# Sparse attention prompt value products moved from fp32 to split float32r (hi/lo) operands, with new buffers and handshakes

A Trainium2 kernel in raw Bass, reviewed for correctness before it was run.

## The reference

~~~python
import jax, jax.numpy as jnp
from jax import lax
import numpy as np
D_MODEL = 2048
BATCH = 1
SEQ = 256
DEPTH = 1
DEC_BATCH = 1
DEC_SEQ = 64
PAST_LEN = 256
CHUNK = 64
M_HEADS = 8
M_DK = 128
M_DV = 128
F_BIAS = 3.0
A_HEADS = 8
A_KV = 2
A_DH = 128
I_HEADS = 8
I_DH = 64
TOPK_MAX = 256
Q_BLOCK = 128
N_MEM = 256
C_HEADS = 4
C_DH = 256
N_BRANCH = 3
BRANCH_W = 1024
D_FF = 5632
CONV_W = 3
ROPE_THETA = 500000.0
ROPE_FRAC = 4
EPS = 1e-6
NEG = -1e30
IN_SPLITS = (M_HEADS * M_DK, M_HEADS * M_DK, M_HEADS * M_DV, M_HEADS * M_DV, M_HEADS, M_HEADS,
             A_HEADS * A_DH, A_KV * A_DH, A_KV * A_DH, I_HEADS * I_DH, I_DH, I_HEADS,
             C_HEADS * C_DH, N_BRANCH * D_MODEL)
IN_WIDTH = sum(IN_SPLITS)
kernel_name = "hybrid_mlstm_dsa_memxattn_convffn_step"
def rmsnorm(x, g):
    x32 = x.astype(jnp.float32)
    y = x32 * lax.rsqrt(jnp.mean(x32 * x32, axis=-1, keepdims=True) + EPS)
    return (y * g.astype(jnp.float32)).astype(x.dtype)
def partial_rope(x, pos):
    d = x.shape[-1]
    r = d // ROPE_FRAC
    half = r // 2
    inv = ROPE_THETA ** (-jnp.arange(half, dtype=jnp.float32) * 2.0 / r)
    ang = pos.astype(jnp.float32)[:, None] * inv[None, :]
    cos = jnp.cos(ang)[None, :, None, :]
    sin = jnp.sin(ang)[None, :, None, :]
    x32 = x.astype(jnp.float32)
    x1 = x32[..., :half]
    x2 = x32[..., half:r]
    out = jnp.concatenate([x1 * cos - x2 * sin, x2 * cos + x1 * sin, x32[..., r:]], axis=-1)
    return out.astype(x.dtype)
def split_in(p):
    outs = []
    off = 0
    for w in IN_SPLITS:
        outs.append(p[..., off:off + w])
        off += w
    return outs
def mlstm_chunk(carry, xs):
    C, n, m = carry
    q, k, v, ig, lf = xs
    L = q.shape[1]
    b = jnp.cumsum(lf, axis=1).transpose(0, 2, 1)
    igT = ig.transpose(0, 2, 1)
    causal = jnp.tril(jnp.ones((L, L), dtype=bool))
    logD = jnp.where(causal, b[..., :, None] - b[..., None, :] + igT[..., None, :], -jnp.inf)
    m_inter = b + m[..., None]
    m_t = jnp.maximum(m_inter, jnp.max(logD, axis=-1))
    D = jnp.exp(logD - m_t[..., None])
    inter = jnp.exp(m_inter - m_t)
    S = jnp.einsum('bthd,bshd->bhts', q, k) * D
    num = (jnp.einsum('bhts,bshv->bthv', S, v)
           + jnp.einsum('bhvd,bthd->bthv', C, q) * inter.transpose(0, 2, 1)[..., None])
    den = jnp.sum(S, axis=-1) + inter * jnp.einsum('bhd,bthd->bht', n, q)
    h = num / jnp.maximum(jnp.abs(den), jnp.exp(-m_t)).transpose(0, 2, 1)[..., None]
    m_new = m_t[..., -1]
    w_s = jnp.exp(b[..., -1:] - b + igT - m_new[..., None])
    decay = jnp.exp(b[..., -1] + m - m_new)
    C_new = decay[..., None, None] * C + jnp.einsum('bhs,bshv,bshd->bhvd', w_s, v, k)
    n_new = decay[..., None] * n + jnp.einsum('bhs,bshd->bhd', w_s, k)
    return (C_new, n_new, m_new), h
def mlstm_scan(q, k, v, ig, lf, state):
    B, T = q.shape[:2]
    L = min(T, CHUNK)
    nc = T // L
    def to_chunks(a):
        return jnp.moveaxis(a.reshape((B, nc, L) + a.shape[2:]), 1, 0)
    state, h = lax.scan(mlstm_chunk, state, (to_chunks(q), to_chunks(k), to_chunks(v),
                                              to_chunks(ig), to_chunks(lf)))
    h = jnp.moveaxis(h, 0, 1).reshape(B, T, M_HEADS * M_DV)
    return h, state
def dsa_block(q, qi, wi, qpos, k_all, v_all, ki_all, topk):
    f32 = jnp.float32
    B, Q = q.shape[:2]
    S = k_all.shape[1]
    chunk_end = (qpos // CHUNK + 1) * CHUNK
    admissible = jnp.arange(S)[None, :] < chunk_end[:, None]
    logits = jnp.einsum('bqhd,bsd->bqhs', qi.astype(f32), ki_all.astype(f32)) * (I_DH ** -0.5)
    score = jnp.einsum('bqhs,bqh->bqs', jax.nn.relu(logits), wi.astype(f32)) * (I_HEADS ** -0.5)
    score = jnp.where(admissible[None], score, NEG)
    _, idx = lax.top_k(score, topk)
    valid = idx < chunk_end[None, :, None]
    gather = jax.vmap(lambda a, i: a[i])
    k_sel = gather(k_all, idx)
    v_sel = gather(v_all, idx)
    qg = q.reshape(B, Q, A_KV, A_HEADS // A_KV, A_DH)
    s = jnp.einsum('bqjgd,bqnjd->bqjgn', qg, k_sel).astype(f32) * (A_DH ** -0.5)
    s = jnp.where(valid[:, :, None, None, :], s, NEG)
    p = jax.nn.softmax(s, axis=-1).astype(v_sel.dtype)
    o = jnp.einsum('bqjgn,bqnjd->bqjgd', p, v_sel)
    return o.reshape(B, Q, A_HEADS * A_DH)
def dsa_attention(q, qi, wi, pos, k_all, v_all, ki_all, topk):
    B, T = q.shape[:2]
    qb = min(T, Q_BLOCK)
    nb = T // qb
    def blocks(a):
        return jnp.moveaxis(a.reshape((B, nb, qb) + a.shape[2:]), 1, 0)
    def one(args):
        bq, bqi, bwi, bpos = args
        return dsa_block(bq, bqi, bwi, bpos, k_all, v_all, ki_all, topk)
    out = lax.map(one, (blocks(q), blocks(qi), blocks(wi), pos.reshape(nb, qb)))
    return jnp.moveaxis(out, 0, 1).reshape(B, T, A_HEADS * A_DH)
def mem_attend(cq, mem_k, mem_v):
    B, T = cq.shape[:2]
    s = jnp.einsum('bthd,bmhd->bhtm', cq, mem_k).astype(jnp.float32) * (C_DH ** -0.5)
    p = jax.nn.softmax(s, axis=-1).astype(mem_v.dtype)
    return jnp.einsum('bhtm,bmhd->bthd', p, mem_v).reshape(B, T, C_HEADS * C_DH)
def mixer(x, pos, past, mstate, mem_k, mem_v, topk, g_mix, w_in, b_ig, b_fg, w_branch, w_out):
    f32 = jnp.float32
    B, T, _ = x.shape
    xn = rmsnorm(x, g_mix)
    (mq, mk, mv, mo, mi, mf, aq, ak, av, iq, ik, iw, cq, gt) = split_in(xn @ w_in)
    q = mq.reshape(B, T, M_HEADS, M_DK).astype(f32)
    k = mk.reshape(B, T, M_HEADS, M_DK).astype(f32) * (M_DK ** -0.5)
    v = mv.reshape(B, T, M_HEADS, M_DV).astype(f32)
    ig = mi.astype(f32) + b_ig.astype(f32)
    lf = jax.nn.log_sigmoid(mf.astype(f32) + b_fg.astype(f32))
    h, new_mstate = mlstm_scan(q, k, v, ig, lf, mstate)
    branch_a = (h * jax.nn.sigmoid(mo.astype(f32))).astype(x.dtype)
    qa = partial_rope(aq.reshape(B, T, A_HEADS, A_DH), pos)
    k_new = partial_rope(ak.reshape(B, T, A_KV, A_DH), pos)
    v_new = av.reshape(B, T, A_KV, A_DH)
    qi = partial_rope(iq.reshape(B, T, I_HEADS, I_DH), pos)
    ki_new = partial_rope(ik.reshape(B, T, 1, I_DH), pos)[:, :, 0]
    if past is None:
        k_all, v_all, ki_all = k_new, v_new, ki_new
    else:
        pk, pv, pki = past
        k_all = jnp.concatenate([pk, k_new.astype(pk.dtype)], axis=1)
        v_all = jnp.concatenate([pv, v_new.astype(pv.dtype)], axis=1)
        ki_all = jnp.concatenate([pki, ki_new.astype(pki.dtype)], axis=1)
    branch_b = dsa_attention(qa, qi, iw, pos, k_all, v_all, ki_all, topk).astype(x.dtype)
    branch_c = mem_attend(cq.reshape(B, T, C_HEADS, C_DH), mem_k, mem_v).astype(x.dtype)
    branches = jnp.stack([branch_a, branch_b, branch_c], axis=2)
    proj = jnp.einsum('btnc,ncd->btnd', branches, w_branch)
    gates = jax.nn.sigmoid(gt.reshape(B, T, N_BRANCH, D_MODEL))
    merged = jnp.sum(gates * proj, axis=2)
    return merged @ w_out, (k_new, v_new, ki_new), new_mstate
def conv_ffn(x, conv_prev, g_ffn, w_up, conv_w, conv_b, w_down):
    T = x.shape[1]
    u = rmsnorm(x, g_ffn) @ w_up
    ext = jnp.concatenate([conv_prev.astype(u.dtype), u], axis=1)
    c = conv_b + ext[:, 0:T] * conv_w[0]
    for j in range(1, CONV_W):
        c = c + ext[:, j:j + T] * conv_w[j]
    gate, val = jnp.split(c, 2, axis=-1)
    y = (jax.nn.silu(gate) * val) @ w_down
    return y, ext[:, -(CONV_W - 1):]
def setup_inputs(seed: int = 0) -> dict:
    key = jax.random.key(seed)
    ks = jax.random.split(key, 28)
    f32 = jnp.float32
    def nrm(k, shape, scale=1.0):
        return jax.random.normal(k, shape, f32) * scale
    F2 = 2 * D_FF
    return {
        "x_prompt": nrm(ks[0], (BATCH, SEQ, D_MODEL)),
        "x_sample": nrm(ks[1], (DEC_BATCH, DEC_SEQ, D_MODEL)),
        "mem_prompt": nrm(ks[2], (BATCH, N_MEM, D_MODEL)),
        "cache_dsa_k": nrm(ks[3], (DEPTH, DEC_BATCH, PAST_LEN, A_KV, A_DH)),
        "cache_dsa_v": nrm(ks[4], (DEPTH, DEC_BATCH, PAST_LEN, A_KV, A_DH)),
        "cache_dsa_kidx": nrm(ks[5], (DEPTH, DEC_BATCH, PAST_LEN, I_DH)),
        "state_mlstm_C": nrm(ks[6], (DEPTH, DEC_BATCH, M_HEADS, M_DV, M_DK), M_DK ** -0.5),
        "state_mlstm_n": nrm(ks[7], (DEPTH, DEC_BATCH, M_HEADS, M_DK), M_DK ** -0.5),
        "state_mlstm_m": nrm(ks[8], (DEPTH, DEC_BATCH, M_HEADS)),
        "state_ffn_conv": nrm(ks[9], (DEPTH, DEC_BATCH, CONV_W - 1, F2)),
        "cache_mem_k": nrm(ks[10], (DEPTH, DEC_BATCH, N_MEM, C_HEADS, C_DH)),
        "cache_mem_v": nrm(ks[11], (DEPTH, DEC_BATCH, N_MEM, C_HEADS, C_DH)),
        "g_mix": 1.0 + nrm(ks[12], (DEPTH, D_MODEL), 0.05),
        "w_in": nrm(ks[13], (DEPTH, D_MODEL, IN_WIDTH), D_MODEL ** -0.5),
        "b_igate": nrm(ks[14], (DEPTH, M_HEADS), 0.1),
        "b_fgate": F_BIAS + nrm(ks[15], (DEPTH, M_HEADS), 0.5),
        "w_branch": nrm(ks[16], (DEPTH, N_BRANCH, BRANCH_W, D_MODEL), BRANCH_W ** -0.5),
        "w_out": nrm(ks[17], (DEPTH, D_MODEL, D_MODEL), D_MODEL ** -0.5),
        "g_mem": 1.0 + nrm(ks[18], (DEPTH, D_MODEL), 0.05),
        "w_mem_kv": nrm(ks[19], (DEPTH, D_MODEL, 2 * C_HEADS * C_DH), D_MODEL ** -0.5),
        "g_ffn": 1.0 + nrm(ks[20], (DEPTH, D_MODEL), 0.05),
        "w_up": nrm(ks[21], (DEPTH, D_MODEL, F2), D_MODEL ** -0.5),
        "conv_w": nrm(ks[22], (DEPTH, CONV_W, F2), CONV_W ** -0.5),
        "conv_b": nrm(ks[23], (DEPTH, F2), 0.02),
        "w_down": nrm(ks[24], (DEPTH, D_FF, D_MODEL), D_FF ** -0.5),
        "g_final": 1.0 + nrm(ks[25], (D_MODEL,), 0.05),
    }
def reference(x_prompt, x_sample, mem_prompt, cache_dsa_k, cache_dsa_v, cache_dsa_kidx,
              state_mlstm_C, state_mlstm_n, state_mlstm_m, state_ffn_conv, cache_mem_k, cache_mem_v,
              g_mix, w_in, b_igate, b_fgate, w_branch, w_out, g_mem, w_mem_kv, g_ffn, w_up,
              conv_w, conv_b, w_down, g_final):
    f32 = jnp.float32
    B, T = x_prompt.shape[:2]
    DB, DT = x_sample.shape[:2]
    P = cache_dsa_k.shape[2]
    pos_p = jnp.arange(T, dtype=jnp.int32)
    pos_s = P + jnp.arange(DT, dtype=jnp.int32)
    topk_p = min(TOPK_MAX, T // 4)
    topk_s = min(TOPK_MAX, (P + DT) // 4)
    xp, xs = x_prompt, x_sample
    pk, pv, pki, pC, pn, pm, pconv, pmk, pmv = [], [], [], [], [], [], [], [], []
    sk, sv, ski, sC, sn, sm, sconv = [], [], [], [], [], [], []
    for l in range(DEPTH):
        lw = (g_mix[l], w_in[l], b_igate[l], b_fgate[l], w_branch[l], w_out[l])
        mkv = rmsnorm(mem_prompt, g_mem[l]) @ w_mem_kv[l]
        mk_p = mkv[..., :C_HEADS * C_DH].reshape(B, N_MEM, C_HEADS, C_DH)
        mv_p = mkv[..., C_HEADS * C_DH:].reshape(B, N_MEM, C_HEADS, C_DH)
        zero_state = (jnp.zeros((B, M_HEADS, M_DV, M_DK), f32), jnp.zeros((B, M_HEADS, M_DK), f32),
                      jnp.zeros((B, M_HEADS), f32))
        a, (k_p, v_p, ki_p), (C_p, n_p, m_p) = mixer(xp, pos_p, None, zero_state, mk_p, mv_p, topk_p, *lw)
        xp = xp + a
        zero_conv = jnp.zeros((B, CONV_W - 1, 2 * D_FF), xp.dtype)
        f, conv_p = conv_ffn(xp, zero_conv, g_ffn[l], w_up[l], conv_w[l], conv_b[l], w_down[l])
        xp = xp + f
        pk.append(k_p); pv.append(v_p); pki.append(ki_p)
        pC.append(C_p.astype(x_prompt.dtype)); pn.append(n_p.astype(x_prompt.dtype)); pm.append(m_p.astype(x_prompt.dtype))
        pconv.append(conv_p); pmk.append(mk_p); pmv.append(mv_p)
        mstate = (state_mlstm_C[l].astype(f32), state_mlstm_n[l].astype(f32), state_mlstm_m[l].astype(f32))
        past = (cache_dsa_k[l], cache_dsa_v[l], cache_dsa_kidx[l])
        a, (k_s, v_s, ki_s), (C_s, n_s, m_s) = mixer(xs, pos_s, past, mstate, cache_mem_k[l], cache_mem_v[l], topk_s, *lw)
        xs = xs + a
        f, conv_s = conv_ffn(xs, state_ffn_conv[l], g_ffn[l], w_up[l], conv_w[l], conv_b[l], w_down[l])
        xs = xs + f
        sk.append(k_s); sv.append(v_s); ski.append(ki_s)
        sC.append(C_s.astype(x_sample.dtype)); sn.append(n_s.astype(x_sample.dtype)); sm.append(m_s.astype(x_sample.dtype))
        sconv.append(conv_s)
    y_prompt = rmsnorm(xp, g_final)
    y_sample = rmsnorm(xs, g_final)
    return (y_prompt, y_sample,
            jnp.stack(pk), jnp.stack(pv), jnp.stack(pki), jnp.stack(pC), jnp.stack(pn), jnp.stack(pm),
            jnp.stack(pconv), jnp.stack(pmk), jnp.stack(pmv),
            jnp.stack(sk), jnp.stack(sv), jnp.stack(ski), jnp.stack(sC), jnp.stack(sn), jnp.stack(sm),
            jnp.stack(sconv))
_drawn_inputs = setup_inputs
def setup_inputs(seed=0):
    import zlib
    import numpy as np
    out = dict(_drawn_inputs(seed))
    spreads = {}
    factors = {'conv_b': 4.487}
    for name, (base, spread) in spreads.items():
        noise = np.random.default_rng([zlib.crc32(name.encode()), seed]).standard_normal(out[name].shape)
        drawn = base * np.exp(spread * noise) if base else spread * noise
        out[name] = __import__('jax').numpy.asarray(drawn.astype(out[name].dtype))
    for name, factor in factors.items():
        out[name] = (out[name] * factor).astype(out[name].dtype)
    return out
~~~

## The kernel before

This version passed the check below.

Parts that the change does not touch are left out, as marked.

~~~python
from contextlib import ExitStack, contextmanager
import numpy as np
import concourse.bass as bass
from concourse import mybir
F32 = mybir.dt.float32
F32R = mybir.dt.float32r
ACT = mybir.ActivationFunctionType
ALU = mybir.AluOpType
AX = mybir.AxisListType
ds = bass.ds
P = 128
D = 2048
TP, TS = 256, 64
T = TP + TS
PAST = 256
SS = PAST + TS
CH = 64
NCH = T // CH
KT = D // P
MH, AH, IH, CHD = 8, 8, 8, 4
NMEM = 256
FF = 5632
FT = FF // P
GROUPS = 4
GT = FT // GROUPS
EPS = 1e-6
NEG = -1e30
TAKEN = -3e38
TOPK_P, TOPK_S = TP // 4, SS // 4
O_MQ, O_MK, O_MV, O_MO = 0, 1024, 2048, 3072
O_IF = 4096
O_AQ = O_IF + 16
O_AK = O_AQ + 1024
O_AV = O_AK + 256
O_IQ = O_AV + 256
O_IKW = O_IQ + 512
O_CQ = O_IKW + 72
O_G = O_CQ + 1024
WIN = O_G + 3 * D
RING = 4
UK = 8
LEAD = 2
U_C, T_C = 0, 0
U_B, T_B = U_C + CHD * 12, T_C + CHD * 3
U_A, T_A = U_B + 18, T_B + 9
U_Q, T_Q = U_A + MH * 8, T_A + MH * 4
U_G, T_G = U_Q + AH * 2, T_Q + AH
U_O, T_O = U_G + KT * 9, T_G + KT * 6
U_F, T_F = U_O + KT * 2, T_O + KT
UF_G, TF_G = GT * 4 + KT * 2, GT * 2 + KT
UNITS = U_F + GROUPS * UF_G
T_END = T_F + GROUPS * TF_G
X_ROWS = (P, P, TS)
KEYS = P + TP
Y_BATCHES = ((0, 0), (0, 1), (1, 0), (1, 1), (2, 0), (2, 1), (0, 2), (0, 3), (1, 2), (1, 3))
X_0, X_2, X_4, X_E = 0, TP, KEYS, KEYS + CH
X_I = X_E
XW = X_I + CH
BRANCHES = (0, 2, 1)
KV_UNITS = [u for n in range(4) for u in (("k", 0, n), ("v", 0, 2 * n), ("k", 1, n), ("v", 0, 2 * n + 1))]
KV_UNITS += [("k", 2, n) for n in range(4)] + [("v", 1, n) for n in range(8)] + [("k", 3, n) for n in range(4)]
KV_LAST = {(kind, h): j for j, (kind, h, n) in enumerate(KV_UNITS)}
U_CQ, T_CQ = len(KV_UNITS), CHD
MEM_SUM, MEM_ROW, X_SUM, X_ROW = 12, 14, 19, 21
WARM = 24
C_SLOTS = {2: (("scores", 0),), 3: (("probs", 0),), 4: (("values", 0), ("scores", 1)), 5: (("probs", 1),),
           6: (("values", 1), ("scores", 2)), 7: (("probs", 2),), 8: (("values", 2), ("scores", 3)), 9: (("probs", 3),),
           10: (("values", 3),)}
C_V_SPLITS = {2: 0, 3: 1, 5: 2, 7: 3}
C_ID, C_ONE, C_TRI = 0, 128, 256
C_COS128, C_SIN128, C_COS64, C_SIN64 = (384 + n * T for n in range(4))
C_ADM = 384 + 4 * T
CW = C_ADM + KEYS
C_FIRST = 384
# ... lines 75 to 135 left out
def layer(nc, a, o):
    with ExitStack() as ctx:
        BASE = (nc.sbuf_base + 63) // 64 * 64
        END = nc.sbuf_usable_end - BASE
        R_RING = 0
        R_XN = R_RING + 3 * RING * UK * P * 4
        R_BC = R_XN + 2 * KT * T * 4
        R_BA = R_BC + 2 * 8 * T * 4
        R_BB = R_BA + 2 * 8 * T * 4
        R_K = R_BB + 2 * 8 * T * 4
        R_S = R_K + CW * 4
        R_W = R_S + 4224
        def at(name, off, shape, dt=F32):
            size = int(np.prod(shape)) * 4
            assert off + size <= END, name
            return nc.alloc_sbuf_tensor_at(name, [P] + shape, dt, offset=BASE + off)
        class Region:
            def __init__(self, off, end):
                self.off, self.end = off, end
            def __call__(self, name, shape, dt=F32):
# ... lines 156 to 166 left out
        K = at("shape_consts", R_K, [CW])
# ... lines 168 to 175 left out
        WE = END
# ... lines 177 to 192 left out
        diag = sums_at("inverse_diagonal", [T])
        zeros = at("zeros", R_BC, [3, P], F32R)
        mboth = at("mem_hi_lo", R_BA, [2, KT, NMEM], F32R)
        mhi, mlo = mboth[:, 0, :, :], mboth[:, 1, :, :]
        ckT = wc("cache_mem_kT", [2, NMEM])
# ... lines 198 to 201 left out
        R_WB = R_W + 29632
# ... lines 203 to 209 left out
        kTp = wb("kT_prompt", [2, TP])
        vnp = wb("v_prompt", [2, 256])
        vns = wb("v_new", [256])
        iw = wb("index_weights", [3, IH])
        acol = wb("ig_minus_b_cols", [3, MH])
        msk = wb("mask_bias", [KEYS + SS])
        rb = Region(R_BB, R_K)
        iqT = rb("index_qT", [4, T + CH])
        ki2 = rb("index_kT", [T])
        kis = rb("index_kT_sample", [SS])
        c_p = at("c_probs", rb.off, [3, NMEM])
        rlp = rb("relu_prompt", [2, KEYS])
        c_pThi = at("c_probsT_hi", rb.off, [2, TP], F32R)
        c_pTs = at("c_probsT_sample", rb.off + 2 * TP * 4, [2, TS])
        rls = rb("relu_sample", [2, SS])
        xr = rb("gate_rows", [2, XW])
        ra = Region(R_BA, R_BB)
        kfhi, kflo = (at("mem_k_" + n, R_BA + i * CHD * 2 * NMEM * 4, [CHD, 2, NMEM], F32R) for i, n in enumerate(("hi", "lo")))
        vraw = ra("vT_raw", [2, T])
        ifw = ra("if_iw_raw", [T])
# ... lines 230 to 232 left out
        mrow, arow, zrow = ra("m_rows", [T + CH]), ra("ig_minus_b", [T + CH]), ra("zeros", [T])
        assert ra.off <= R_BB - 2 * TP * 4
        c_pTlo = at("c_probsT_lo", R_BB - 2 * TP * 4, [2, TP], F32R)
        wa = Region(R_W, R_WB)
        a_all = wa("a_features", [2, 4 * TP + 4 * P])
        DE = wa("decays", [2, KEYS])
# ... lines 239 to 244 left out
        SD = wa("scores_decayed", [KEYS + P])
# ... lines 246 to 250 left out
        def a_prompt(e, n):
            return a_all[:, e, n * TP:n * TP + TP]
        def a_sample(i, n):
            return a_all[:, i % 2, 4 * TP + n * P:4 * TP + n * P + P]
        def a_stored(h):
            return 64 * (h // 2) + (64 if h % 2 else 16)
        wp = Region(wb.off, WE)
        qp = wp("q_prompt", [2, 2, TP])
        qs = wp("q_sample", [2, 2, TS])
        qsh = wp("q_swapped", [T])
        wq = Region(R_W, R_W + 4 * 4 * T)
        pp = wq("probs_prompt", [2, KEYS])
        ps = wq("probs_sample", [3 * P])
        q_st = wq("q_stats", [3, 5])
        wt = Region(R_W + 2 * 4 * 4 * (T + CH), R_W + 2 * 4 * 4 * (T + CH) + 4 * (2 * KEYS + 3 * P))
        pTp = wt("probsT_prompt", [2, KEYS])
        pTs = wt("probsT_sample", [3 * P])
        wg = Region(R_W, WE)
        mghi = wg("merged_hi", [KT, T], F32R)
        mglo = wg("merged_lo", [KT, T], F32R)
        kg = Region(R_K + C_COS128 * 4, R_S)
        th = kg("gate_tanh", [3, T])
        acc = kg("merged_sum", [T])
        gtmp = wg("merged_tmp", [T])
        hT = at("hT", R_BC, [KT, T])
        h2_all = at("h_square", R_K + C_COS128 * 4, [3 * P])
        h2 = h2_all[:, 0:T]
        hacc = at("h_square_sum", R_K + (C_COS128 + 3 * P) * 4, [3 * P])
        wf = Region(R_W, WE)
        yhi = wf("y_hi", [GT, T], F32R)
        ylo = wf("y_lo", [GT, T], F32R)
        E2 = T + 4
        ext = wf("u_ext", [2, E2])
# ... lines 284 to 286 left out
        fnv = wf("ffn_norm_var", [3, T])
        hg = at("h_scaled", R_BA, [KT, TP])
        hgs = at("h_scaled_sample", R_BA + KT * TP * 4, [KT, TS])
        ytok = at("y_tokens", R_XN, [3, D])
        gates = nc.dram_tensor("gate_scratch", (MH, 2, XW), F32, kind="Internal").ap()
        psum = [ctx.enter_context(nc.psum_tensor(f"bank{n}", [P, 512], F32)) for n in range(8)]
        G, M = psum[0:2], psum[2:8]
        y_banks = M[0:5] + G
        K_BANKS = ((M[4], M[5]), (M[2], M[3]), (M[0],), (M[4], M[5]))
        def sem(name):
            return ctx.enter_context(nc.semaphore(name))
# ... lines 298 to 317 left out
        c_kh, c_kl, c_vh, c_vl, c_qh, c_ql = (sem("c_" + n) for n in ("k_hi", "k_lo", "v_hi", "v_lo", "q_hi", "q_lo"))
        c_sc, c_nm, c_exp, c_pn, c_pt, c_pTa, c_pTd, c_pv, c_hi, c_lo = (sem("c_" + n) for n in (
            "scores", "negmax", "exp", "probs", "transposes", "pT_act", "pT_dve", "values", "hi", "lo"))
        b_vx, b_gx, b_v, b_if, b_iw, b_sw, b_rp, b_kio, b_vo = (
            sem("b_" + n) for n in ("v_transposed", "gates_transposed", "v_tokens", "if_rows",
                                    "index_w", "swapped", "roped", "k_out", "v_out"))
        i_lg, i_relu, i_acc, i_key = (sem("i_" + n) for n in ("logits", "relu", "score", "sample_keys"))
        g_0, g_f8, g_l, g_a, g_X, g_xo, g_mo = (sem("g_" + n) for n in ("zeros", "f_rows", "ln", "ig_minus_b", "rows",
                                                                         "rows_out", "m_out"))
        a_dm, a_De, a_s0, a_vn, a_sd, a_tok, a_s1, a_dn, a_hn, a_hT, a_co, a_cn, a_ga, a_hi, a_lo, a_out = (
            sem("a_" + n) for n in ("masked", "decays", "scores", "v_tokens", "decayed", "values", "states", "denominators",
                                    "h_tokens", "h_turned", "C_prompt", "C_sample", "gated", "hi", "lo", "C_out"))
        g_e = sem("g_exp_minus_m")
        a_de, a_ds = [sem(f"a_rows_in{e}") for e in range(2)], sem("a_pair_in")
        a_tri = sem("a_pair_mask")
        r_own, q_sw, q_rope, q_sc, q_nm, q_exp, q_pn, q_pt, q_pT, q_pv, q_hi, q_lo = (
            sem("q_" + n) for n in ("rotating", "swapped", "roped", "scores", "negmax", "exp", "probs",
                                    "transposes", "pT", "values", "hi", "lo"))
        m_sum, m_hi, m_lo = (sem("m_" + n) for n in ("sum", "hi", "lo"))
        f_us, f_ext, f_c0, f_conv, f_th, f_y, f_hi, f_lo, f_rms = (
            sem("f_" + n) for n in ("state", "ext", "tap2", "conv", "tanh", "y", "hi", "lo", "rms"))
        h_sq, h_sum, h_hi, h_lo, h_g, h_last = (sem("h_" + n) for n in ("square", "square_sum", "hi", "lo", "scaled", "last_tile"))
        y_T, y_act, y_dve, y_out, u_out = (
            sem(n) for n in ("y_transposed", "y_tokens_act", "y_tokens_dve", "y_out", "u_out"))
        KD = (UK, GT - UK)
        def v_units(w, slot):
            return w[:, slot, :, :].rearrange("p (k two) c -> p k (two c)", two=2)
        def y_store(eng, n):
            u, half = Y_BATCHES[2 * n][0], Y_BATCHES[2 * n][1] // 2
            eng.wait_ge(y_act, n + 1)
            eng.wait_ge(y_dve, n + 1)
            if u < 2:
                c = slice(half * (D // 2), (half + 1) * (D // 2))
                eng.dma_start(o["y_prompt"][0].rearrange("(u p) n -> u p n", p=P)[u][:, c], ytok[:, u, c]).then_inc(y_out, 16)
            else:
# ... lines 353 to 442 left out
        def _(pe):
# ... lines 444 to 512 left out
            def turn(out, in_):
                return pe.transpose(out, in_, ident[0:in_.shape[0], 0:in_.shape[0]])
            def mm(out, lhsT, rhs, first=True, last=True):
                return pe.matmul(out, lhsT, rhs, start=first, stop=last)
            def square_sums(n, starts):
# ... lines 518 to 648 left out
            def a_values(h, e):
# ... lines 650 to 656 left out
                if e:
                    pe.wait_ge(a_ds, 96 * (h // 2 + 1))
                    mm(out[2], SD[:, KEYS:KEYS + P], v[2], True, False)
                    mm(out[2], qi[:, 0, :], cs[:, 0, 0:P + 1], False, False)
                    last = mm(out[2], qi[:, 1, :], cs[:, 1, 0:P + 1], False, True)
                last.then_inc(a_tok, 1)
                mm(M[3][:, 0:P + 1], kw[:, 0, :], v[0], True, False)
                last = mm(M[3][:, 0:P + 1], kw[:, 1, :], v[1], False, True)
                if e:
                    for n in range(2):
# ... lines 667 to 723 left out
                    pe.wait_ge(q_lo, i)
                else:
                    pe.wait_ge(a_lo, MH)
                    pe.wait_ge(a_co, MH)
                pe.wait_ge(q_pn, i + 1)
                for e in range(2):
                    for s in range(3):
                        turn(M[3 + e][:, s * P:s * P + P], pp[:, e, s * P:s * P + P])
                for s in range(3):
                    last = turn(M[5][:, s * P:s * P + P], ps[:, s * P:s * P + P])
                last.then_inc(q_pt, 1)
            def q_values(i):
                j = i // 2
                v = slice(j * P, j * P + P)
                pe.wait_ge(q_pT, i + 1)
                for e in range(2):
                    mm(M[3][:, e * TP:e * TP + TP], vnp[:, 0, v], pTp[:, e, 0:TP], True, False)
                    mm(M[3][:, e * TP + P:e * TP + TP], vnp[:, 1, v], pTp[:, e, TP:KEYS], False, True)
                mm(M[4][:, 0:P], cvB[:, 0, v], pTs[:, 0:P], True, False)
                mm(M[4][:, 0:P], cvB[:, 1, v], pTs[:, P:2 * P], False, False)
                mm(M[4][:, 0:P], vns[:, v], pTs[:, 2 * P:3 * P], False, True).then_inc(q_pv, 1)
            pl, before = place(U_Q, T_Q), head(MH // 2 - 1, 1)
            for t in range(AH):
                tile_x(pl, t, 2 * t)
                if t == 0:
                    pe.wait_ge(a_lo, MH - 1)
                    pe.wait_ge(a_co, MH - 1)
                    a_scores(before, MH // 2 - 1, 1)
                elif t == 1:
                    a_values(MH - 1, 1)
                elif t % 2 == 0:
                    if t == 2:
                        a_turn(MH - 1)
# ... lines 757 to 759 left out
                elif t > 4:
                    q_values(t // 2 - 2)
            def merge_tiles(pl, stages):
                for n in range(4):
                    for b in range(3):
                        tile_x(pl, 6 * n + b, 9 * n + 2 * b)
                        if n == 0 and stages:
                            for stage, i in stages[b]:
                                stage(i)
                    for m, b in enumerate(BRANCHES):
                        if n == 0 and b == 1 and stages:
                            pe.wait_ge(q_lo, AH // 2)
                        multiply(pl, 6 * n + 3 + m, [(9 * n + 6 + m, bhi[b], blo[b], 0, UK)], T)
                        if n == 0 and m == 0 and stages:
                            q_values(3)
            merge_tiles(place(U_G, T_G), (((q_probsT, 2), (q_scores, 3)), ((q_values, 2),), ((q_probsT, 3),)))
            for i in range(1, KT // 4):
                merge_tiles(place(U_G, T_G, i, 36, 24), ())
            pe.wait_ge(m_lo, UK + 1)
            with pe.Fori(0, KT // 2) as i:
# ... lines 780 to 841 left out
        def _(act):
# ... lines 843 to 846 left out
            def split(pl, *units):
                for j in units:
                    j += LEAD
                    act.wait_ge(raw_in[pl.slot(j)], pl.loads(j))
                    act.wait_ge(w_used, pl.free(j))
                    act.copy(whi[:, pl.slot(j), :, :], raw[:, pl.slot(j), :, :]).then_inc(w_hi, 1)
            def read_tile(pl, t, j, out, m=P, n=T, func=ACT.Copy, scale=1.0, bias=None):
                act.wait_ge(w_used, pl.through(j))
# ... lines 855 to 873 left out
            def x_hi(q):
                act.wait_ge(n_x, q + 1)
                act.copy(xhi[:, 2 * q:2 * q + 2, :], xsc[:, q % 2, :, :]).then_inc(n_hi, 1)
            act.wait_ge(t_ones, 1)
            act.activation(warm[:, 1:2], warm[:, 0:1], ACT.Sqrt)
# ... lines 879 to 899 left out
            def c_pT0(h):
                act.wait_ge(c_pt, h + 1)
                act.copy(c_pThi[:, 1, :], M[0][:, 0:TP]).then_inc(c_pTa, 1)
                act.copy(c_pThi[:, 0, :], M[5][:, 0:TP]).then_inc(c_pTa, 1)
                act.copy(c_pTs[:, 0, :], M[5][:, TP:T]).then_inc(c_pTa, 1)
            def c_k_hi(h):
                act.wait_ge(c_kf, h + 1)
                act.wait_ge(w_used, pl.through(U_CQ - 1))
                act.copy(kfhi[:, h, :, :], kf[:, h, :, :]).then_inc(c_kh, 1)
            def c_v_hi(h):
                act.wait_ge(c_mvn, h + 1)
                act.wait_ge(n_lo, UK)
                if h >= 2:
                    act.wait_ge(c_pv, 2 * h - 2)
                act.copy(mvhi[:, h % 2, :, :], mv[:, h, :, :]).then_inc(c_vh, 1)
            def c_q_hi(n):
                h, d = n // 2, n % 2
                if h >= 2:
                    act.wait_ge(c_sc, h - 1)
                act.wait_ge(w_used, pl.through(U_CQ + 2 * n + 1))
                act.copy(cqhi[:, h % 2, d, :], G[pl.bank(T_CQ + n)][:, 0:TP]).then_inc(c_qh, 1)
            def c_his(h):
                for d in range(2):
                    act.wait_ge(c_pv, h * 2 + (d + 3))
                    act.copy(bhi[2][:, h * 2 + d, :], M[3 + d][:, 0:T]).then_inc(c_hi, 1)
            def v_tokens(p):
                act.wait_ge(t_inv, 1)
# ... lines 927 to 962 left out
            def relus(n):
                for e in range(2):
                    act.wait_ge(i_lg, 4 * n + e + 1)
                    if n:
                        act.wait_ge(i_acc, 6 * (n - 1) + 2 * e + 2)
                    act.activation(rlp[:, e, :], M[3 + e][:, 0:KEYS], ACT.Relu, scale=0.125).then_inc(i_relu, 1)
                for e in range(2):
                    act.wait_ge(i_lg, 4 * n + e + 3)
                    if n:
                        act.wait_ge(i_acc, 6 * (n - 1) + e + 5)
                    act.activation(rls[0:TS, e, :], M[(5, 0)[e]][0:TS, 0:SS], ACT.Relu, scale=0.125).then_inc(i_relu, 1)
            pl = place(U_B, T_B)
            for t in range(9):
# ... lines 976 to 979 left out
                if 1 <= t < 5:
                    act.copy(iqT[:, t - 1, CH:T], G[b][:, CH:T]).then_inc(bank_read[b], 1)
                elif 5 <= t < 7:
                    act.copy(kTp[:, t - 5, :], G[b][:, 0:TP])
                    act.copy(kTs[:, t - 5, PAST:SS], G[b][:, TP:T]).then_inc(bank_read[b], 1)
                for name, h in C_SLOTS.get(2 * CHD + t, ()):
                    stages[name](h)
# ... lines 987 to 1015 left out
            def a_tokens(h):
                act.wait_ge(a_s0, h + 1)
                n = 3 if h % 2 else 2
                act.copy(vt[:, 0:n, 0:P], M[1][:, 0:n * P].rearrange("p (s v) -> p s v", s=n)).then_inc(a_vn, 1)
            def a_states(h, stored):
                act.wait_ge(a_s1, h + 1)
                if stored is not None:
                    act.wait_ge(a_out, stored)
                act.copy(co[:, 0, 0:P + 1], M[3][:, 0:P + 1]).then_inc(a_co, 1)
            def a_tokens_scaled(h):
                act.wait_ge(a_dn, h + 1)
# ... lines 1027 to 1041 left out
            def a_head(i, h, e, lo, stored):
                pl = head(i, e)
                for t in range(4):
                    split(pl, 2 * t, 2 * t + 1)
                    if t == 0:
# ... lines 1047 to 1053 left out
                        else:
                            act.copy(vt[:, :, P], K[:, C_ONE:C_ONE + 3])
                            act.wait_ge(b_vx, 1)
                            act.copy(vnp[:, :, :], M[0][:, :].rearrange("p (u c) -> p u c", u=2))
                            act.wait_ge(a_pad, 1)
                            act.copy(vns[0:TS, :], M[1][0:TS, 0:256]).then_inc(b_v, 1)
                    if t == 1:
                        if h is not None:
                            a_states(h, stored)
                    if t == 2:
                        if h is not None:
                            a_tokens_scaled(h)
                        read_head(pl, i, t, e, 2)
                    if t == 3:
                        if h is not None:
                            a_his(h)
                        read_head(pl, i, t, e, 3, func=ACT.Tanh, scale=0.5)
            def head(i, e):
                return place(U_A + 8 * e, T_A + 4 * e, i, 16, 8)
            kv_stored(act)
            a_head(0, None, 0, None, None)
            act.wait_ge(g_mo, 32)
            a_head(0, 0, 1, None, None)
            for i in range(1, MH // 2):
                for e in range(2):
                    h = i * 2 + (e - 1)
                    a_head(i, h, e, h, a_stored(h - 1))
            def q_exps(i):
                act.wait_ge(q_nm, i + 1)
                for e in range(2):
                    for u, keys in enumerate((slice(0, P), slice(P, KEYS))):
                        c = 2 * u + e
                        act.activation(pp[:, e, keys], pp[:, e, keys], ACT.Exp, bias=q_st[:, 1, c:c + 1],
                                       accum_out=q_st[:, 2, c:c + 1])
                act.activation(ps[:, 0:SS], ps[:, 0:SS], ACT.Exp, bias=q_st[:, 1, 4:5],
                               accum_out=q_st[:, 2, 4:5]).then_inc(q_exp, 1)
            def q_pTs(i):
                act.wait_ge(q_pt, i + 1)
                for e in range(2):
                    act.copy(pTp[:, e, :], M[3 + e][:, 0:KEYS])
                act.copy(pTs[:, :], M[5][:, 0:3 * P]).then_inc(q_pT, 1)
            def q_his(i):
                act.wait_ge(q_pv, i + 1)
                act.copy(bhi[1][:, 2 * i:2 * i + 2, 0:TP], M[3][:, :].rearrange("p (e t) -> p e t", e=2))
                act.copy(bhi[1][:, 2 * i:2 * i + 2, TP:T], M[4][:, 0:P].rearrange("p (e t) -> p e t", e=2)).then_inc(q_hi, 1)
            pl = place(U_Q, T_Q)
            act.wait_ge(b_kio, 48)
            for t in range(AH):
                i, e, b = t // 2, t % 2, pl.bank(t)
                split(pl, 2 * t, 2 * t + 1)
                if t == 0:
                    a_exps(MH - 1, 1)
                if t == 3:
                    q_exps(0)
                act.wait_ge(w_used, pl.through(2 * t + 1))
                if i >= 2:
                    act.wait_ge(q_sc, i - 1)
                act.copy(qp[:, i % 2, e, :], G[b][:, 0:TP])
                act.copy(qs[:, i % 2, e, :], G[b][:, TP:T]).then_inc(bank_read[b], 1)
                if t == 0:
                    a_tokens(MH - 1)
# ... lines 1115 to 1124 left out
                elif i > 1:
                    q_his(i - 2)
            def merge_tiles(i, stages):
                pl = place(U_G, T_G, i, 36, 24)
                for n in range(4):
# ... lines 1130 to 1145 left out
            act.wait_ge(b_vo, 32)
            merge_tiles(0, (((q_pTs, 2), (q_exps, 3)), ((q_his, 2),), ((q_pTs, 3),)))
            for i in range(1, KT // 4):
                merge_tiles(i, ())
            def square(pl, e, k, summed):
                act.wait_ge(bank_read[pl.bank(e)], pl.bank_read(e))
                act.wait_ge(h_sum, summed)
                act.activation(h2, hT[:, k, :], ACT.Square).then_inc(h_sq, 1)
            def last_square():
                act.wait_ge(h_sum, 2 * KT + 1)
                for u in range(3):
                    act.wait_ge(h_last, u + 1)
                    t = slice(u * P, u * P + X_ROWS[u])
                    act.activation(h2[:, t], hT[:, KT - 1, t], ACT.Square).then_inc(h_sq, 1)
            for k0, k1, done in ((0, 2, hT_in), (2, KT, hT_rest)):
# ... lines 1161 to 1168 left out
            def conv_inputs(pl, e, pair, col):
                act.copy(ext[:, e, TP + 2:TP + 4], ccols[:, 4:6, col]).then_inc(f_ext, 1)
                act.wait_ge(f_ext, pair * 2 + (e + 1))
                act.wait_ge(bank_read[pl.bank(e)], pl.bank_read(e))
                act.activation(cbuf[:, e, 0:T + 2], ext[:, e, 2:E2], ACT.Identity, scale=ccols[:, 2, ds(col, 1)],
                               bias=ccols[:, 3, ds(col, 1)]).then_inc(f_c0, 1)
                act.copy(ustate[:, 0:2, col], ext[:, e, TP:TP + 2])
                act.copy(ustate[:, 2:4, col], ext[:, e, E2 - 2:E2]).then_inc(f_us, 1)
            def y_part(f, pair):
                act.wait_ge(f_y, pair + 2)
# ... lines 1179 to 1234 left out
        def _(dve):
# ... lines 1236 to 1248 left out
            def read_tile(pl, t, j, out, m=P, n=T):
                dve.wait_ge(w_used, pl.through(j))
                b = pl.bank(t)
                dve.tensor_copy(out, G[b][0:m, 0:n]).then_inc(bank_read[b], 1)
            def lo_part(out, x, hi, done):
                dve.tensor_tensor(out, x, f32(hi), ALU.subtract).then_inc(done, 1)
            def rms(which, n, total, v):
# ... lines 1256 to 1438 left out
            def accs(n):
                for e in range(2):
                    h = 2 * n + e
                    dve.wait_ge(i_relu, 4 * n + e + 1)
                    for u, keys in enumerate((slice(0, P), slice(P, KEYS))):
                        w = iw[:, u, h:h + 1]
                        if h == 0:
                            dve.tensor_scalar(score[u], rlp[:, e, keys], w, None, ALU.mult).then_inc(i_acc, 1)
                        else:
                            dve.wait_ge(i_acc, 6 * n + 2 * e + u - (1 if e else 3))
                            dve.scalar_tensor_tensor(score[u], rlp[:, e, keys], w, score[u],
                                                     ALU.mult, ALU.add).then_inc(i_acc, 1)
                for e in range(2):
                    h = 2 * n + e
                    dve.wait_ge(i_relu, 4 * n + e + 3)
                    w = iw[0:TS, 2, h:h + 1]
                    if h == 0:
                        dve.tensor_scalar(score[2], rls[0:TS, e, :], w, None, ALU.mult).then_inc(i_acc, 1)
                    else:
                        dve.wait_ge(i_acc, 6 * n + 5 if e else 6 * n)
                        dve.scalar_tensor_tensor(score[2], rls[0:TS, e, :], w, score[2],
                                                 ALU.mult, ALU.add).then_inc(i_acc, 1)
            def swap(n, out, in_, mask):
                if n >= 2:
# ... lines 1463 to 1536 left out
            def a_decay(h, e):
# ... lines 1538 to 1543 left out
                if e:
                    dve.tensor_tensor(SD[:, KEYS:KEYS + P], M[2][:, KEYS:KEYS + P], DEs[:, :], ALU.mult)
                    q = a_sample(h // 2, 0)
                    for n in range(2):
                        r = slice(n * CH, n * CH + CH)
                        dve.tensor_scalar(kws[r, n, :], M[0][r, TP:KEYS], DEs[r, n * CH + CH - 1:n * CH + CH], None, ALU.mult)
                        last = dve.tensor_tensor(qi[:, n, r], q[:, r], DEi[:, n, :], ALU.mult)
# ... lines 1551 to 1598 left out
                    if t == 3 and before is not None:
                        a_gated(before, 1 - e)
                        a_los(before)
                    if rounds[t]:
                        select(*rounds[t])
            def head(i, e):
                return place(U_A + 8 * e, T_A + 4 * e, i, 16, 8)
            kv_stored(dve)
            dve.wait_ge(i_acc, 6 * 4)
            own.did(dve.tensor_tensor(msk[:, 0:KEYS], msk[:, 0:KEYS], K[:, C_ADM:C_ADM + KEYS], ALU.add))
            own.settle()
            assert (TOPK_P // 8, TOPK_S // 8) == (MH, MH + 2)
            every = (0, 1, 2)
            a_head(head(0, 0), 0, 0, 0, ((), every, (2,), (2,)), None)
            a_head(head(0, 1), 0, 1, 1, ((), every, (), ()), None)
            for i in range(1, MH // 2):
                for e in range(2):
                    h = i * 2 + e
                    a_head(head(i, e), i, h, e, ((), every, (), ()), a_stored(h - 2))
            for u in range(3):
                own.did(dve.tensor_scalar(score[u], score[u], -2e38, NEG, ALU.is_gt, ALU.mult))
            own.settle()
            own.did(dve.memset(ps[:, SS:3 * P], 0.0))
            own.did(dve.tensor_copy(msk[0:CH, 0:P], K[0:CH, C_ADM:C_ADM + P]))
            own.did(dve.tensor_copy(msk[64:P, KEYS:KEYS + SS], msk[0:64, KEYS:KEYS + SS]))
            own.settle()
            def q_masked(i):
                dve.wait_ge(q_sc, i + 1)
                for e in range(2):
                    dve.scalar_tensor_tensor(pp[:, e, :], M[e][:, 0:KEYS], P ** -0.5, msk[:, 0:KEYS], ALU.mult, ALU.add)
                own.did(dve.scalar_tensor_tensor(ps[:, 0:SS], M[2][:, 0:SS], P ** -0.5, msk[:, KEYS:KEYS + SS], ALU.mult, ALU.add))
                own.settle()
                dve.tensor_reduce(q_st[:, 0, 0:2], pp[:, :, 0:P], AX.X, ALU.max)
                dve.tensor_reduce(q_st[:, 0, 2:4], pp[:, :, P:KEYS], AX.X, ALU.max)
                own.did(dve.tensor_reduce(q_st[:, 0, 4:5], ps[:, 0:SS], AX.X, ALU.max))
                own.settle()
                dve.tensor_scalar(q_st[:, 1, :], q_st[:, 0, :], -1.0, None, ALU.mult).then_inc(q_nm, 1)
            def q_probs(i):
                dve.wait_ge(q_exp, i + 1)
                own.did(dve.reciprocal(q_st[:, 0, :], q_st[:, 2, :]))
                own.settle()
                for e in range(2):
                    for u, keys in enumerate((slice(0, P), slice(P, KEYS))):
                        c = 2 * u + e
                        dve.tensor_scalar(pp[:, e, keys], pp[:, e, keys], q_st[:, 0, c:c + 1], None, ALU.mult)
                dve.tensor_scalar(ps[:, 0:SS], ps[:, 0:SS], q_st[:, 0, 4:5], None, ALU.mult).then_inc(q_pn, 1)
            def q_los(i):
                dve.wait_ge(q_hi, i + 1)
                lo, hi = blo[1][:, 2 * i:2 * i + 2, :], f32(bhi[1][:, 2 * i:2 * i + 2, :])
                dve.tensor_tensor(lo[:, :, 0:TP], M[3][:, :].rearrange("p (e t) -> p e t", e=2), hi[:, :, 0:TP], ALU.subtract)
                dve.tensor_tensor(lo[:, :, TP:T], M[4][:, 0:P].rearrange("p (e t) -> p e t", e=2), hi[:, :, TP:T],
                                  ALU.subtract).then_inc(q_lo, 1)
            pl = place(U_Q, T_Q)
            for t in range(AH):
                i, e = t // 2, t % 2
                split(pl, 2 * t, 2 * t + 1)
                if t == 0:
                    a_decay(MH - 1, 1)
                dve.wait_ge(bank_read[pl.bank(t)], pl.bank_read(t))
                if t:
                    dve.wait_ge(q_rope, t)
                dve.stream_shuffle(qsh[0:32, 0:TP], qp[0:32, i % 2, e, :], SWAP128)
                dve.stream_shuffle(qsh[0:32, TP:T], qs[0:32, i % 2, e, :], SWAP128).then_inc(q_sw, 1)
                if t == 1:
                    a_combine(MH - 1, 1, a_stored(MH - 2))
                if t >= 2 and e == 0:
                    if t == 2:
                        a_gated(MH - 1, 1)
                        a_los(MH - 1)
                    q_masked(i - 1)
                if t >= 2 and e:
                    q_probs(i - 1)
                    if i > 1:
                        q_los(i - 2)
            def merge_tiles(i, stages):
                pl = place(U_G, T_G, i, 36, 24)
                for n in range(4):
                    for b in range(3):
                        split(pl, 9 * n + 2 * b, 9 * n + 2 * b + 1)
                        if n == 0 and stages:
                            for stage, j in stages[b]:
                                stage(j)
                    for m, b in enumerate(BRANCHES):
                        t = 6 * n + 3 + m
                        if n == 0 and m == 1 and stages:
                            q_los(3)
                        split(pl, 9 * n + 6 + m)
                        dve.wait_ge(w_used, pl.through(9 * n + 6 + m))
# ... lines 1687 to 1689 left out
                        dve.scalar_tensor_tensor(gtmp[:, :] if m else acc[:, :], th[:, b, :], 1.0, G[bank][:, 0:T],
                                                 ALU.add, ALU.mult).then_inc(bank_read[bank], 1)
                        dve.wait_ge(bank_read[bank], pl.bank_read(t))
                        if m:
                            add = dve.tensor_tensor(acc[:, :], acc[:, :], gtmp[:, :], ALU.add)
                            if m == 1:
                                own.did(add)
                                own.settle()
                            else:
                                add.then_inc(m_sum, 1)
                    dve.wait_ge(m_hi, i * 4 + (n + 1))
                    dve.scalar_tensor_tensor(mglo[:, i * 4 + n, :], acc[:, :], 0.5, f32(mghi[:, i * 4 + n, :]),
                                             ALU.mult, ALU.subtract).then_inc(m_lo, 1)
            dve.wait_ge(a_out, 32 * MH)
            dve.wait_ge(b_vo, 32)
            merge_tiles(0, (((q_masked, 3),), ((q_probs, 3), (q_los, 2)), ()))
            for i in range(1, KT // 4):
                merge_tiles(i, ())
            def add_h(pl, e, k, j=None):
                dve.wait_ge(w_used, pl.through(2 * e + 1 if j is None else j))
                b = pl.bank(e)
                dve.tensor_tensor(hT[:, k, :], hT[:, k, :], G[b][:, 0:T], ALU.add).then_inc(bank_read[b], 1)
            def add_square(squared, summed):
                dve.wait_ge(h_sq, squared)
                dve.wait_ge(h_sum, summed)
                dve.tensor_tensor(hacc[:, 0:T], hacc[:, 0:T], h2, ALU.add).then_inc(h_sum, 1)
            dve.memset(hacc[:, :], 0.0).then_inc(h_sum, 1)
            def out_pair(i, there):
                pl = place(U_O, T_O, i, 4, 2)
                def parts(e):
                    k = i * 2 + e
# ... lines 1721 to 1774 left out
            for g in range(GROUPS):
                up(g, 0, True)
                with own.loop(1, GT, 4) as f:
                    up(g, f, False)
# ... lines 1779 to 1834 left out
        def _(pool):
# ... lines 1836 to 1916 left out
            pool.wait_ge(g_X, 1)
            pool.dma_start(gates[:, :, :], xr[0:MH, :, :]).then_inc(g_xo, 16)
            pool.dma_start(o["p_m"][0].rearrange("o h -> h o"), mrow[0:MH, TP - 1:TP]).then_inc(g_mo, 16)
            pool.dma_start(o["s_m"][0].rearrange("o h -> h o"), mrow[0:MH, T - 1:T]).then_inc(g_mo, 16)
# ... lines 1921 to 1956 left out
            pool.wait_ge(a_pad, 1)
            pool.wait_ge(g_xo, 16)
            for e in range(2):
                a_load(e, e)
# ... lines 1961 to 1984 left out
OUTS = {"y_prompt": (1, TP, D), "y_sample": (P, D // 2), "p_k": (P, 2, TP), "p_v": (1, 1, TP, 2, 128), "kidx": (64, T),
# ... lines 1986 to 2040 left out
def kernel(**inputs):
# ... lines 2042 to 2045 left out
    for name, x in lay_out({n: np.asarray(x) for n, x in inputs.items()}).items():
        arrays[f"in_{name}"] = np.ascontiguousarray(x)
        a[name] = nc.dram_tensor(f"in_{name}", x.shape, F32, kind="ExternalInput").ap()
    for name, shape in OUTS.items():
        o[name] = nc.dram_tensor(f"out_{name}", shape, F32, kind="ExternalOutput").ap()
# ... lines 2051 to 2054 left out
~~~

## The change

The change replaces the fp32 matmuls for the prompt part of `q_values` with three float32r products, hi·hi, hi·lo and lo·hi, accumulated in one bank for both heads of a pair. ScalarE writes the high parts of the transposed probabilities and of the prompt values. VectorE subtracts them from the originals to form the low parts. The new tiles reuse space in the mLSTM work area and in the unfinished tail of branch b's output. The semaphores `q_pl`, `q_vh` and `q_vl` order the new work.

~~~diff
--- before.py
+++ after.py
@@ -262,10 +262,13 @@
         pp = wq("probs_prompt", [2, KEYS])
         ps = wq("probs_sample", [3 * P])
         q_st = wq("q_stats", [3, 5])
         wt = Region(R_W + 2 * 4 * 4 * (T + CH), R_W + 2 * 4 * 4 * (T + CH) + 4 * (2 * KEYS + 3 * P))
-        pTp = wt("probsT_prompt", [2, KEYS])
+        pThi = wt("probsT_prompt_hi", [2, KEYS], F32R)
         pTs = wt("probsT_sample", [3 * P])
+        pTlo = at("probsT_prompt_lo", wt.end + 1536, [2, KEYS], F32R)
+        vnhi = at("v_prompt_hi", R_BB + 6 * T * 4, [2, 256], F32R)
+        vnlo = at("v_prompt_lo", R_BB + (8 + 6) * T * 4 + 512, [2, 256], F32R)
         wg = Region(R_W, WE)
         mghi = wg("merged_hi", [KT, T], F32R)
         mglo = wg("merged_lo", [KT, T], F32R)
         kg = Region(R_K + C_COS128 * 4, R_S)
@@ -329,8 +332,9 @@
                                     "h_tokens", "h_turned", "C_prompt", "C_sample", "gated", "hi", "lo", "C_out"))
         g_e = sem("g_exp_minus_m")
         a_de, a_ds = [sem(f"a_rows_in{e}") for e in range(2)], sem("a_pair_in")
         a_tri = sem("a_pair_mask")
+        q_pl, q_vh, q_vl = (sem("q_" + n) for n in ("pT_lo", "v_hi", "v_lo"))
         r_own, q_sw, q_rope, q_sc, q_nm, q_exp, q_pn, q_pt, q_pT, q_pv, q_hi, q_lo = (
             sem("q_" + n) for n in ("rotating", "swapped", "roped", "scores", "negmax", "exp", "probs",
                                     "transposes", "pT", "values", "hi", "lo"))
         m_sum, m_hi, m_lo = (sem("m_" + n) for n in ("sum", "hi", "lo"))
@@ -735,11 +739,15 @@
             def q_values(i):
                 j = i // 2
                 v = slice(j * P, j * P + P)
                 pe.wait_ge(q_pT, i + 1)
-                for e in range(2):
-                    mm(M[3][:, e * TP:e * TP + TP], vnp[:, 0, v], pTp[:, e, 0:TP], True, False)
-                    mm(M[3][:, e * TP + P:e * TP + TP], vnp[:, 1, v], pTp[:, e, TP:KEYS], False, True)
+                pe.wait_ge(q_pl, 2 * i + 2)
+                pe.wait_ge(q_vl, 1)
+                both = M[3][:, :].rearrange("p (e t) -> p e t", e=2)
+                for u, (out, r) in enumerate(((both, slice(0, TP)), (both[:, :, P:TP], slice(TP, KEYS)))):
+                    mm(out, vnhi[:, u, v], pThi[:, :, r], u == 0, False)
+                    mm(out, vnhi[:, u, v], pTlo[:, :, r], False, False)
+                    mm(out, vnlo[:, u, v], pThi[:, :, r], False, u == 1)
                 mm(M[4][:, 0:P], cvB[:, 0, v], pTs[:, 0:P], True, False)
                 mm(M[4][:, 0:P], cvB[:, 1, v], pTs[:, P:2 * P], False, False)
                 mm(M[4][:, 0:P], vns[:, v], pTs[:, 2 * P:3 * P], False, True).then_inc(q_pv, 1)
             pl, before = place(U_Q, T_Q), head(MH // 2 - 1, 1)
@@ -1073,8 +1081,10 @@
             kv_stored(act)
             a_head(0, None, 0, None, None)
             act.wait_ge(g_mo, 32)
             a_head(0, 0, 1, None, None)
+            act.wait_ge(i_acc, 6 * 4)
+            act.copy(vnhi[:, :, :], vnp[:, :, :]).then_inc(q_vh, 1)
             for i in range(1, MH // 2):
                 for e in range(2):
                     h = i * 2 + (e - 1)
                     a_head(i, h, e, h, a_stored(h - 1))
@@ -1089,9 +1099,9 @@
                                accum_out=q_st[:, 2, 4:5]).then_inc(q_exp, 1)
             def q_pTs(i):
                 act.wait_ge(q_pt, i + 1)
                 for e in range(2):
-                    act.copy(pTp[:, e, :], M[3 + e][:, 0:KEYS])
+                    act.copy(pThi[:, e, :], M[3 + e][:, 0:KEYS])
                 act.copy(pTs[:, :], M[5][:, 0:3 * P]).then_inc(q_pT, 1)
             def q_his(i):
                 act.wait_ge(q_pv, i + 1)
                 act.copy(bhi[1][:, 2 * i:2 * i + 2, 0:TP], M[3][:, :].rearrange("p (e t) -> p e t", e=2))
@@ -1610,8 +1620,11 @@
             assert (TOPK_P // 8, TOPK_S // 8) == (MH, MH + 2)
             every = (0, 1, 2)
             a_head(head(0, 0), 0, 0, 0, ((), every, (2,), (2,)), None)
             a_head(head(0, 1), 0, 1, 1, ((), every, (), ()), None)
+            dve.wait_ge(q_vh, 1)
+            dve.wait_ge(g_xo, 16 * 2)
+            lo_part(vnlo[:, :, :], vnp[:, :, :], vnhi[:, :, :], q_vl)
             for i in range(1, MH // 2):
                 for e in range(2):
                     h = i * 2 + e
                     a_head(head(i, e), i, h, e, ((), every, (), ()), a_stored(h - 2))
@@ -1632,8 +1645,12 @@
                 dve.tensor_reduce(q_st[:, 0, 2:4], pp[:, :, P:KEYS], AX.X, ALU.max)
                 own.did(dve.tensor_reduce(q_st[:, 0, 4:5], ps[:, 0:SS], AX.X, ALU.max))
                 own.settle()
                 dve.tensor_scalar(q_st[:, 1, :], q_st[:, 0, :], -1.0, None, ALU.mult).then_inc(q_nm, 1)
+            def q_pT_los(i):
+                dve.wait_ge(q_pT, i + 1)
+                for e in range(2):
+                    lo_part(pTlo[:, e, :], M[3 + e][:, 0:KEYS], pThi[:, e, :], q_pl)
             def q_probs(i):
                 dve.wait_ge(q_exp, i + 1)
                 own.did(dve.reciprocal(q_st[:, 0, :], q_st[:, 2, :]))
                 own.settle()
@@ -1664,8 +1681,10 @@
                 if t >= 2 and e == 0:
                     if t == 2:
                         a_gated(MH - 1, 1)
                         a_los(MH - 1)
+                    if i > 1:
+                        q_pT_los(i - 2)
                     q_masked(i - 1)
                 if t >= 2 and e:
                     q_probs(i - 1)
                     if i > 1:
@@ -1701,9 +1720,9 @@
                     dve.scalar_tensor_tensor(mglo[:, i * 4 + n, :], acc[:, :], 0.5, f32(mghi[:, i * 4 + n, :]),
                                              ALU.mult, ALU.subtract).then_inc(m_lo, 1)
             dve.wait_ge(a_out, 32 * MH)
             dve.wait_ge(b_vo, 32)
-            merge_tiles(0, (((q_masked, 3),), ((q_probs, 3), (q_los, 2)), ()))
+            merge_tiles(0, (((q_pT_los, 2), (q_masked, 3)), ((q_probs, 3), (q_los, 2)), ((q_pT_los, 3),)))
             for i in range(1, KT // 4):
                 merge_tiles(i, ())
             def add_h(pl, e, k, j=None):
                 dve.wait_ge(w_used, pl.through(2 * e + 1 if j is None else j))
~~~

## The check

The check is the build for the chip, then a run in the instruction-level simulator with its race detector on. The run must end, and the outputs must be finite and agree with the reference within bounds. The ways it can end:

A. it passes
B. a data race: two accesses to the same memory (SBUF, PSUM or DRAM) that nothing orders, a PSUM bank conflict among them
C. a semaphore race: a wait that different increments can meet, or an increment or clear that is not ordered with a wait and can change what the wait sees
D. deadlock or hang: instructions wait on each other for ever, whether the build finds the cycle, the simulator stops, or the run times out
E. NaN or inf turns up in an output or on the way
F. wrong values: finite, but they differ from the reference by more than the check allows
G. a read of memory that was never written or still holds another tile's data, or an access out of bounds
H. the build refuses the kernel: no space, an operand or instruction that the hardware rules do not allow, or a check of the builder such as low-precision accumulation
I. the chip stops the program with an error

## The review, before the run

**Shapes and flags.** `both` is [128, 2, 256], which is 512 fp32 and exactly one bank. The u=0 products cover all of it. The u=1 products cover `both[:, :, P:TP]` with keys `TP:KEYS`, the same mapping as the old per-head pair. Only the first matmul has `start=True`, so nothing clears a partial sum. All operands are F32R and were written as F32R. The dropped lo·lo term is negligible.

**M[3] and M[4].** PE fills them in `q_probsT`. ACT copies them and raises `q_pT`, and DVE reads them only after `wait_ge(q_pT, i + 1)`. PE overwrites them after `wait_ge(q_pl, 2 * i + 2)`. DVE adds two per pair, giving 2, 4, 6 and 8. Safe.

**pThi and pTlo reuse.** `q_probsT(i+1)` waits on `q_lo`, which follows `q_hi` and `q_pv` of pair i. No overwrite can meet a read.

**Stage order.** DVE runs `q_pT_los(0)` at t=4, before `q_masked(1)`. ACT must therefore run `q_pTs(0)` before `q_exps(1)`. The loop lines are hidden, but the merge list has `(q_pTs, 2), (q_exps, 3)` in that order. In the merge, `q_pT_los(3)` at b=2 precedes PE's `q_values(3)` after m=0. No cycle found.

**pTlo placement.** It spans R_W+18432 to R_W+21504. `mglo[:, 0]` starts at R_W+20480 and overlaps it, but DVE writes that after `q_los(3)`, so after `q_values(3)`. The earlier mLSTM tenants are partly hidden. PE's waits on `a_lo` and `a_co` cover its own reads. The full count of the output DMAs of `co` (`a_out`) is not waited on until just before the merge, so an overlap with `co` would race. The 1536-byte skip suggests this was considered.

**vnhi.** R_BB+7680 to 9728 overlaps `kis` and `rlp`. `act.wait_ge(i_acc, 6 * 4)` matches 6 increments for each of 4 rounds, and DVE itself waits for 24 before its first head. ACT wrote `vnp` a whole head earlier, with PE round trips between, so the read back is ordered. `q_his(3)` overwrites `vnhi` only after `q_pv` reaches 4.

**vnlo.** R_BB+18432 to R_K. The `rb` sizes add to 6144+1280+1280+3072+2560+4096 = 18432, so `xr` ends exactly where `vnlo` starts. `q_los(3)` overwrites it only after the last product.

**The least trusted place** is `dve.wait_ge(g_xo, 16 * 2)`. The only increment in view is `pool.dma_start(gates[:, :, :], xr[0:MH, :, :]).then_inc(g_xo, 16)`. That one DMA already stores all of `xr`. Pool's own guard before loading the rows is `pool.wait_ge(g_xo, 16)`. A DMA contributes 16, so the visible total is 16.

A second increment would have to come from hidden code. If issued before Pool's wait and unordered with the first, it would make that wait for 16 ambiguous. If issued later, it would have to finish without needing DVE beyond head 1. Nothing in view needs one: `gates` is stored whole, `p_m` and `s_m` use `g_mo`, and `vnlo` does not overlap `xr`.

If the total stays at 16, DVE stops after `a_head(head(0, 1), ...)`. `q_vl` is never raised and DVE never reaches its later weight splits. PE, ACT and Pool then starve behind it, and the run cannot end.

**Other.** The new tiles fit below END and three more semaphores should fit. Both inputs of each `lo_part` have legal placement, with at most one in PSUM.

Chances: A 0.33, B 0.09, C 0.02, D 0.49, E 0.01, F 0.02, G 0.02, H 0.02, I 0.00.

Forecast: D

## The result

The version deadlocked.

~~~text
DeadlockException: Deadlock detected!
simulate(): machine quiescent with 43 timeline(s) still parked — deadlock:
  core 0 I-11312: parked on SemWait { wait: SyncWait { sync_type: semaphore, id: 202, ant_name: Some("a_states"), wait_mode: sem_ge_imm, wait_value: Some(2), wait_reg: None }, receive_overhead_ns: 4 }
  core 0 I-13937: parked on SemWait { wait: SyncWait { sync_type: semaphore, id: 194, ant_name: Some("g_rows_out"), wait_mode: sem_ge_imm, wait_value: Some(32), wait_reg: None }, receive_overhead_ns: 7 }
  core 0 I-13939: parked on DeviceAcquire { device: Engine { engine: DVE, component: WAIT_STAGE }, role: OTHER, parts: DeviceParts { mask: 65535, mode: 0 } }
  core 0 I-13941: parked on DeviceAcquire { device: Engine { engine: DVE, component: WAIT_STAGE }, role: OTHER, parts: DeviceParts { mask: 65535, mode: 0 } }
  core 0 I-13943: parked on DeviceAcquire { device: Engine { engine: DVE, component: WAIT_STAGE }, role: OTHER, parts: DeviceParts { mask: 65535, mode: 0 } }
  core 0 I-16145: parked on SemWait { wait: SyncWait { sync_type: semaphore, id: 206, ant_name: Some("a_C_prompt"), wait_mode: sem_ge_reg, wait_value: None, wait_reg: Some("Pool_tmp_16132") }, receive_overhead_ns: 8 }
  core 0 I-3721: parked on DeviceAcquire { device: Engine { engine: PE, component: WAIT_STAGE }, role: OTHER, parts: DeviceParts { mask: 65535, mode: 0 } }
  core 0 I-3721: parked on SemWait { wait: SyncWait { sync_type: semaphore, id: 120, ant_name: Some("w_lo"), wait_mode: sem_ge_imm, wait_value: Some(89), wait_reg: None }, receive_overhead_ns: 29 }
  core 0 I-3722: parked on DeviceAcquire { device: Engine { engine: PE, component: WAIT_STAGE }, role: OTHER, parts: DeviceParts { mask: 65535, mode: 0 } }
  core 0 I-3723: parked on DeviceAcquire { device: Engine { engine: PE, component: WAIT_STAGE }, role: OTHER, parts: DeviceParts { mask: 65535, mode: 0 } }
  core 0 I-3724: parked on DeviceAcquire { device: Engine { engine: PE, component: WAIT_STAGE }, role: OTHER, parts: DeviceParts { mask: 65535, mode: 0 } }
  core 0 I-3725: parked on DeviceAcquire { device: Engine { engine: PE, component: WAIT_STAGE }, role: OTHER, parts: DeviceParts { mask: 65535, mode: 0 } }
  core 0 I-3726: parked on DeviceAcquire { device: Engine { engine: PE, component: WAIT_STAGE }, role: OTHER, parts: DeviceParts { mask: 65535, mode: 0 } }
  core 0 I-3727: parked on DeviceAcquire { device: Engine { engine: PE, component: WAIT_STAGE }, role: OTHER, parts: DeviceParts { mask: 65535, mode: 0 } }
[cut]
~~~

## The repair

A later version passed the same check. Against the failing version:

~~~diff
--- before.py
+++ after.py
@@ -1616,19 +1616,19 @@
             kv_stored(dve)
             dve.wait_ge(i_acc, 6 * 4)
             own.did(dve.tensor_tensor(msk[:, 0:KEYS], msk[:, 0:KEYS], K[:, C_ADM:C_ADM + KEYS], ALU.add))
             own.settle()
             assert (TOPK_P // 8, TOPK_S // 8) == (MH, MH + 2)
             every = (0, 1, 2)
             a_head(head(0, 0), 0, 0, 0, ((), every, (2,), (2,)), None)
             a_head(head(0, 1), 0, 1, 1, ((), every, (), ()), None)
             dve.wait_ge(q_vh, 1)
-            dve.wait_ge(g_xo, 16 * 2)
+            dve.wait_ge(g_xo, 16)
             lo_part(vnlo[:, :, :], vnp[:, :, :], vnhi[:, :, :], q_vl)
             for i in range(1, MH // 2):
                 for e in range(2):
                     h = i * 2 + e
                     a_head(head(i, e), i, h, e, ((), every, (), ()), a_stored(h - 2))
             for u in range(3):
                 own.did(dve.tensor_scalar(score[u], score[u], -2e38, NEG, ALU.is_gt, ALU.mult))
             own.settle()
             own.did(dve.memset(ps[:, SS:3 * P], 0.0))
~~~

## Why

**The fault.** The change adds this to VectorE's program, between the second and third heads:

`dve.wait_ge(g_xo, 16 * 2)`

The only increment of `g_xo` in the lines shown is on Pool:

`pool.dma_start(gates[:, :, :], xr[0:MH, :, :]).then_inc(g_xo, 16)`

One DMA adds 16, so the visible total is 16 and the wait asks for 32. The two stores after it, of `p_m` and `s_m`, add to `g_mo` and not to `g_xo`. Pool's own guard, `pool.wait_ge(g_xo, 16)`, asks for exactly that one DMA.

**How the message comes about.** The sixth name in the `g_` list is `rows_out`, so `g_rows_out` in the message is `g_xo`. I-13937 is parked on it with `wait_value: Some(32)`. I-13939, I-13941 and I-13943 are parked on the DVE's `WAIT_STAGE`.

In code order, VectorE runs `a_head(head(0, 0), ...)` and `a_head(head(0, 1), ...)`, then waits on `q_vh`, then on `g_xo`. ScalarE raises `q_vh` after `a_head(0, 0, 1, None, None)` and before its loop over later heads. That wait has therefore passed, and VectorE stands at the next one. After it come `lo_part(vnlo...)`, the increment of `q_vl`, and the loop over heads with i from 1.

The other engines fall in behind:

- PE's I-3721 waits for `w_lo` to reach 89. The line that raises `w_lo` is not shown. It fits the low half of the weight split, which VectorE does inside the heads it cannot reach. The figure 89 cannot be counted out from the lines shown.
- I-11312 waits for `a_states` (`a_s1`) to reach 2. In `a_states(h, stored)` that is h = 1, which ScalarE calls in the first pass of its loop (i = 1, e = 0). This comes after its increment of `q_vh`. The increment of `a_s1` is not shown.
- Pool's I-16145 waits on `a_C_prompt` (`a_co`), which ScalarE raises in `a_states` after the wait where it is parked.

No ring of engines at the root is in view. One wait asks for a count that nothing in the lines shown delivers, and the rest starve.

**The repair.** Its single changed line is `dve.wait_ge(g_xo, 16)`, and the later version passed. This is a cure. Sixteen is the full count of the single DMA that stores `xr`, so the wait still means that the store has landed. Nothing else in the added float32r path was altered, so the new tiles, the three-product accumulation and the `q_pl`, `q_vh` and `q_vl` handshakes stood as written.

The ordering may not be needed at all. The `rb` tiles through `xr` add to 18432 bytes if `Region` packs them without gaps, and `vnlo` starts at R_BB + (8 + 6) * 320 * 4 + 512 = R_BB + 18432. Removing the wait is not run.

**Not settled.** The message does not print the value of `g_xo`. That it stood at 16 rests on the one visible increment and on the repaired run passing at 16. Parts of Pool's and of the other engines' programs are left out, so an increment there that needs later VectorE work is not strictly excluded. Either way the wait for 32 could not be met where it stood.

## On a chip

The same wait would hang on a chip, because VectorE would wait for a count that no instruction in view supplies, and the execute would time out. This rests on the code and on the Trainium skill, "Debugging Trainium Hangs", which gives unsatisfiable semaphore waits as a cause of kernel hangs; no chip run is shown.

## The review in hindsight

The review forecast D and named the faulty line. The deciding step was to set `dve.wait_ge(g_xo, 16 * 2)` against the increments in view: "A DMA contributes 16, so the visible total is 16." It also checked that the neighbouring stores use `g_mo`, that Pool's guard asks for 16, and that `vnlo` does not overlap `xr`. The consequence it stated, "PE, ACT and Pool then starve behind it", is what the message shows.

The 0.33 left for A matches the opening the review named, a second increment in hidden lines, and the printed text could not rule that out. The doubt it left open about `pTlo` and `co` did not bear on the result: the repaired version keeps that placement and passed the check with its race detector on.

## What to carry to other kernels

When a change adds a wait on an existing semaphore, list every increment of that semaphore and add them up before reading further. The new threshold must be a count that is reached without help from anything behind the wait. An older wait on the same semaphore is a quick cross-check: here Pool waited for 16 on the very DMA for which the new wait wanted 32. The Trainium skill, "DMA: Bandwidth & Descriptors", says that the full 16 means all of a DMA's data has landed, unless another DMA in flight shares the semaphore, so a wait on this one DMA, issued with an increment of 16, needs no second 16.
